# A change to a kernel

A Trainium2 kernel in raw Bass. Each change is traced through the code before it is run; then its result is given, and at the end why.

## The inputs

From the reference program:

~~~python
D_MODEL = 1024
BATCH = 1
SEQ = 1024
DEPTH = 1
PLE_DIM = 256
MIX_WIDTH = D_MODEL
POOL_WIDTH = MIX_WIDTH // 2
POOL_WINDOWS = (2, 4, 8, 16)
N_POOL_GROUPS = len(POOL_WINDOWS)
POOL_GROUP = POOL_WIDTH // N_POOL_GROUPS
HEAD_DIM = 64
ATTN_WIDTH = MIX_WIDTH - POOL_WIDTH
N_Q_HEADS = ATTN_WIDTH // HEAD_DIM
N_KV_HEADS = 2
GQA_GROUP = N_Q_HEADS // N_KV_HEADS
KV_WIDTH = N_KV_HEADS * HEAD_DIM
IN_WIDTH = POOL_WIDTH + ATTN_WIDTH + 2 * KV_WIDTH
WINDOW = 128
BLOCK = 128
D_FF = 4 * D_MODEL
LN_EPS = 1e-5
DEEPNORM_ALPHA = (2 * DEPTH) ** 0.25
DEEPNORM_BETA = (8 * DEPTH) ** -0.25
NEG_INF = -1e30
CHUNK = 64
N_PREV_CHUNKS = 8
BAND = (N_PREV_CHUNKS + 1) * CHUNK
H_A = 8
H_B = 8
W_A = H_A * HEAD_DIM
W_B = H_B * HEAD_DIM
W_MIX = W_A + W_B
W_IN = 3 * W_MIX
REL_CLIP = 128
SB_BLOCK = 128
D_FF_2 = 2816
CONV_WIDTH = 3
N_MOD = 6
EPS = 1e-6
_drawn_inputs = setup_inputs
def setup_inputs(seed=0):
    out = dict(first_inputs(seed))
    for name, value in second_inputs(seed + 1).items():
        if name != "x":
            out[name + "_2"] = value
    return out
def setup_inputs(seed=0):
    import zlib
    import numpy as np
    out = dict(_drawn_inputs(seed))
    spreads = {}
    factors = {'attn_sinks': 8.0, 'ln1_b': 2.676, 'b_ple_gate': 8.0, 'conv_b_2': 5.569}
    for name, (base, spread) in spreads.items():
        noise = np.random.default_rng([zlib.crc32(name.encode()), seed]).standard_normal(out[name].shape)
        drawn = base * np.exp(spread * noise) if base else spread * noise
        out[name] = __import__('jax').numpy.asarray(drawn.astype(out[name].dtype))
    for name, factor in factors.items():
        out[name] = (out[name] * factor).astype(out[name].dtype)
    return out
~~~

## The kernel

This version passes the check below. Parts that the changes do not touch are left out, as marked.

~~~python
import concourse.bass as bass
from concourse import mybir
from contextlib import ExitStack
F32 = mybir.dt.float32
F32R = mybir.dt.float32r
I32 = mybir.dt.int32
ALU = mybir.AluOpType
ACT = mybir.ActivationFunctionType
ds = bass.ds
P = 128
D = 1024
S = 1024
KT = D // P
RT = S // P
HB = 512
# ... lines 16 to 18 left out
QSCALE = 0.125
DFF = 4096
DFF2 = 2816
W1 = 2
WA = 5
# ... lines 24 to 36 left out
    table, unit, tile, chunk, loads = {}, 0, 0, 0, [0, 0]
    for name, n, units in SEGMENTS:
        rows, at = [], list(loads)
# ... lines 40 to 45 left out
        per = [at[0] - loads[0], at[1] - loads[1]]
# ... lines 47 to 53 left out
SEG = stream_table()
class Chain:
    def __init__(self, eng, sem):
        self.eng, self.sem, self.base, self.n, self.at = eng, sem, 0, 0, None
    def enter(self, i, per):
        self.base += self.n
        self.at, self.per, self.n = i, per, 0
    def leave(self, times):
        assert self.n == self.per, (self.n, self.per)
        self.base, self.at, self.n = self.base + times * self.per, None, 0
    def link(self, ins):
        ins.then_inc(self.sem, 1)
        self.n += 1
        if self.at is None:
            self.eng.wait_ge(self.sem, self.base + self.n)
        else:
# ... lines 70 to 77 stand in the diff
    out = out[0]
    ctx = ExitStack()
    with ctx:
        ctx.enter_context(nc.allow_non_contiguous_dma("per-feature vectors go to partitions"))
        def sem(name):
            return ctx.enter_context(nc.semaphore(name))
# ... lines 84 to 88 left out
        def place(name, shape, dt, at):
            return nc.alloc_sbuf_tensor_at(name, shape, dt, offset=at)
        KB = 1024
        R_T = region(64 * KB)
        R_A = region(32 * KB)
        R_H = region(32 * KB)
        R_M = region(32 * KB)
        R_S = region(20 * KB)
        R_W = region(10 * KB)
        R_B = region(26 * KB)
# ... lines 99 to 103 left out
        actT_hi = place("actT_hi", [P, KT, S], F32R, R_T)
        actT_lo = place("actT_lo", [P, KT, S], F32R, R_T + 32 * KB)
        acc = place("acc", [P, RT, D], F32, R_A)
        ypool = place("ypool", [P, 4, S], F32, R_A)
        o1 = place("o1", [P, RT, HB], F32, R_A + 16 * KB)
        hid_hi = place("hid_hi", [P, 4, S], F32R, R_H)
        hid_lo = place("hid_lo", [P, 4, S], F32R, R_H + 16 * KB)
        rows2 = place("rows2", [P, RT, D], F32, R_H)
# ... lines 112 to 124 stand in the diff
        evac = place("evac", [P, 2, S], F32, R_B)
        row_a = place("row_a", [P, D], F32, R_B + 8 * KB)
# ... lines 127 to 140 left out
        prob1 = place("prob1", [P, 2, 2 * P], F32, R_B + 8 * KB)
        pT1_hi = place("pT1_hi", [P, 2, 2 * P], F32R, R_B + 10 * KB)
        pT1_lo = place("pT1_lo", [P, 2, 2 * P], F32R, R_B + 12 * KB)
        NA = WA * P
        prob2 = place("prob2", [P, 2, NA], F32, R_B)
        pT2_hi = place("pT2_hi", [P, 2, NA], F32R, R_B + 5 * KB)
        pT2_lo = place("pT2_lo", [P, 2, NA], F32R, R_B + 10 * KB)
        bias2 = place("bias2", [P, 2, NA], F32, R_B + 15 * KB)
        bias_up = place("bias_up", [P, 2, NA], F32, R_B + 20 * KB)
        logit = place("logit", [P, 3, HB], F32, R_B)
# ... lines 151 to 159 left out
        ident = small("ident", [P, P])
# ... lines 161 to 192 left out
        wcnt_i = small("wcnt_i", [P, 16], I32)
# ... lines 194 to 199 stand in the diff
        w_ready = sem("w_ready")
        tile_done = sem("tile_done")
        m_rows = sem("m_rows")
        t_free = sem("t_free")
        x_used = sem("x_used")
        m_free = sem("m_free")
# ... lines 206 to 211 stand in the diff
        setup = sem("setup")
# ... lines 213 to 220 left out
        v_done = sem("v_done")
        s_done = sem("s_done")
        nm_ready = sem("nm_ready")
        p_ready = sem("p_ready")
        pt_done = sem("pt_done")
        pt_hi_s = sem("pt_hi_s")
        pt_lo_s = sem("pt_lo_s")
        pv_done = sem("pv_done")
# ... lines 229 to 238 left out
        o_done = sem("o_done")
# ... lines 240 to 262 left out
        bias_rdy = sem("bias_rdy")
        b_s = sem("b_s")
        b_l = sem("b_l")
# ... lines 266 to 273 left out
        b_pv = sem("b_pv")
# ... lines 275 to 279 left out
        TILE = {n: SEG[n]["tile"] for n in SEG}
        CH = {n: SEG[n]["chunk"] for n in SEG}
        UN = {n: SEG[n]["unit"] for n in SEG}
# ... lines 283 to 287 left out
        BSTEPS = [(hh, hf, kt) for hh in range(2) for hf in range(2) for kt in range(4 * hf + 3, -1, -1)]
        NB = len(BSTEPS)
# ... lines 290 to 295 stand in the diff
            w_in_t = w_in.rearrange("(k p) n -> p k n", p=P)
# ... lines 297 to 299 left out
            in2_t = w_in2.rearrange("(k p) n -> p k n", p=P)
            up_t = w_up.rearrange("(k p) n -> p k n", p=P)
            def raw_k(slot, a, b):
                return raw[:, slot, a * P:b * P].rearrange("p (k n) -> p k n", n=P)
# ... lines 304 to 329 left out
            with sp.Fori(0, SEG["ff"]["n"]) as i:
                for c, (u, slot, _, _) in enumerate(SEG["ff"]["rows"]):
# ... lines 332 to 334 left out
                    else:
                        sp.dma_start(raw[:, slot, 0:D], w_ff2[ds((i * 4 + (c - 4)) * P, P), :]).then_inc(raw_in[slot], 16)
            with sp.Fori(0, SEG["gate"]["n"]) as i:
                for c, (u, slot, _, _) in enumerate(SEG["gate"]["rows"]):
# ... lines 339 to 350 stand in the diff
            def up_units(name, i, i0):
                nh = sum(r_[0] == "S" for r_ in SEG[name]["rows"]) // 2
                for c, (u, slot, _, _) in enumerate(SEG[name]["rows"]):
                    room(name, None if isinstance(i, int) else i, c)
                    if u == "S":
                        col = i * (4 * P) + ((c // 2) * P + (c % 2) * DFF2 + i0 * 4 * P)
# ... lines 357 to 364 left out
        def _(pool):
# ... lines 366 to 404 left out
            def split(name, i, c):
                seg = SEG[name]
                u, slot, load, t = seg["rows"][c]
                g, size = UN[name] + c, (10 * P if name == "gate" else 8 * P)
                at = 0 if i is None else i
                def val(per, base):
                    return base if i is None else at * per + base
                pool.wait_ge(raw_in[slot], val(seg["per"][slot], load))
                if u == "M":
# ... lines 414 to 428 stand in the diff
                src = raw[:, slot, 0:size]
                nk = size // P
                pool.tensor_tensor(hi.rearrange("p (k n) -> p k n", n=P), src.rearrange("p (k n) -> p k n", n=P),
                                   ones[:, :].unsqueeze(1).to_broadcast([P, nk, P]), ALU.mult).then_inc(split_hi, 1)
# ... lines 433 to 438 stand in the diff
                else:
                    with pool.Fori(0, SEG[name]["n"]) as i:
# ... lines 441 to 443 left out
        def _(pe):
            pe.wait_ge(consts, 1)
            def passes(out_ap, a_hi, a_lo, b_hi, b_lo, start, stop, check=False):
                pe.matmul(out_ap, a_hi, b_hi, start=start, stop=False, skip_group_check=check)
                pe.matmul(out_ap, a_hi, b_lo, start=False, stop=False, skip_group_check=check)
                return pe.matmul(out_ap, a_lo, b_hi, start=False, stop=stop, skip_group_check=check)
# ... lines 450 to 466 left out
            def tile(i, per_u, u, per_t, t, rows=None):
                pe.wait_ge(w_ready, i * per_u + (u + 1))
                if not isinstance(i, int) or t + per_t * i >= 2:
                    pe.wait_ge(t_free, i * per_t + (t - 1))
                if rows is not None:
                    pe.wait_ge(m_free, i * 8 + rows)
                tile_mm(t % 2).then_inc(tile_done, 1)
# ... lines 474 to 489 left out
            def pool_mix(g):
# ... lines 491 to 494 left out
                for half in range(2):
                    last = passes(pt[:, half, :], pwr_hi[:, g, :], pwr_lo[:, g, :],
# ... lines 497 to 531 stand in the diff
                        last = passes(pt[:, hh, qt * 64:(qt + 1) * 64], pT_hi[:, s % 2, j * P:(j + 1) * P],
                                      pT_lo[:, s % 2, j * P:(j + 1) * P], v_hi[:, kt, 64 * hh:64 * hh + 64],
# ... lines 534 to 542 stand in the diff
                outputs(15)
            pe.wait_ge(tp_lo, TPJ["x"] + 16)
            for t in range(6):
                tile(0, 0, t, 0, t)
                if t == 5:
# ... lines 548 to 561 stand in the diff
                    pe.wait_ge(w_ready, u + 4 * c + 4)
                    for r in range(RT):
# ... lines 564 to 628 left out
                gate_back(i, 1)
# ... lines 630 to 640 stand in the diff
                    if hh:
                        pe.wait_ge(bias_cp, i * 4 + (2 * pp + hh))
                    for c0 in range(0, NA, HB):
                        c1 = min(c0 + HB, NA)
# ... lines 645 to 660 stand in the diff
                    hh, hf, kt = BSTEPS[s]
# ... lines 662 to 669 stand in the diff
                    _, n, co = bcols(hf, kt)
# ... lines 671 to 674 left out
                    last = pe.matmul(o, tri[:, which, :], sp_lo[:, s % 2, 0:n], start=False, stop=True,
                                     skip_group_check=True)
                    if sm is not None:
                        last.then_inc(sm, 1)
# ... lines 679 to 684 stand in the diff
                        last = passes(pt[:, hh, qt * 64:(qt + 1) * 64], wt_hi[:, s % 2, j * P:(j + 1) * P],
                                      wt_lo[:, s % 2, j * P:(j + 1) * P], v_hi[:, kt, 64 * hh:64 * hh + 64],
                                      v_lo[:, kt, 64 * hh:64 * hh + 64], s % 12 == 0 and j == 0, False, True)
                    last.then_inc(b_pv, 1)
                scores(0)
# ... lines 690 to 695 stand in the diff
                            sums_of(s - 2, 1, None)
                    if 1 <= s <= NB:
                        at(b_sp, s)
# ... lines 699 to 712 stand in the diff
            pe.wait_ge(gb_rows, 2)
# ... lines 714 to 732 left out
        def _(act):
# ... lines 734 to 769 left out
            def tile_out(i, per, t, buf, func=ACT.Copy, **kw):
                act.wait_ge(tile_done, i * per + (t + 1))
                if not isinstance(i, int) or t + per * i >= 2:
                    act.wait_ge(x_used, i * per + (t - 1))
                act.activation(buf[:, t % 2, :], pd[:, t % 2, :], func, **kw).then_inc(t_free, 1)
# ... lines 775 to 777 left out
            for t in range(5):
                tile_out(0, 0, t, evac_att)
                if t:
                    act.wait_ge(pool_mm, t)
# ... lines 782 to 788 stand in the diff
                    act.activation(prob[:, s % 2, 0:n], prob[:, s % 2, 0:n], ACT.Exp, bias=nmx[:, s:s + 1],
                                   accum_out=den[:, s:s + 1]).then_inc(p_ready, 1)
                def parts(s):
                    n = (min(s % 8, W - 1) + 1) * P
# ... lines 793 to 813 stand in the diff
            for g in range(4):
                act.activation(actT_hi[:, g, :], ypool[:, g, :], ACT.Copy).then_inc(yp_hi, 1)
# ... lines 816 to 854 left out
            def row_squares(n0):
# ... lines 856 to 858 left out
                act.wait_ge(sq_done, n0 + RT)
                act.activation(rms[:, 0:8], ssq[:, 0:8], ACT.Sqrt, bias=eps[:, 1:2], scale=1.0 / D)\
                    .then_inc(ss_done, 1)
# ... lines 862 to 890 stand in the diff
                    if s < NB:
                        n = cols(s)
# ... lines 893 to 899 stand in the diff
                        act.activation(logit[:, (s - 2) % 3, 0:n], logit[:, (s - 2) % 3, 0:n], ACT.Exp)\
                            .then_inc(b_w, 1)
                    if s < NB:
                        n = cols(s)
                        at(b_t, s + 1)
                        act.activation(soft[:, s % 2, 0:n], soft[:, s % 2, 0:n], ACT.Exp).then_inc(b_exp, 1)
# ... lines 906 to 917 stand in the diff
# ... lines 918 to 959 left out
        def _(dve):
            ch = Chain(dve, vchain)
            link = ch.link
            def split(hi, lo, src, sem_):
                link(dve.tensor_copy(hi, src))
                dve.tensor_tensor(lo, src, hi.bitcast(F32), ALU.subtract).then_inc(sem_, 1)
# ... lines 966 to 990 left out
            for g in range(4):
# ... lines 992 to 1005 left out
                dve.sem_inc(x_used, 1)
                if g:
# ... lines 1008 to 1027 stand in the diff
                    if sinks is None:
                        dve.tensor_scalar(nmx[:, s:s + 1], mx[:, s:s + 1], -1.0, None, ALU.mult)\
                            .then_inc(nm_ready, 1)
                    else:
                        h = sinks + 4 * (s // 8)
                        dve.tensor_scalar(nmx[:, s:s + 1], mx[:, s:s + 1], sink[:, h:h + 1], -1.0,
                                          ALU.max, ALU.mult).then_inc(nm_ready, 1)
# ... lines 1035 to 1047 stand in the diff
                    link(dve.tensor_tensor(den[:, :], den[:, :], sden[:, :], ALU.add))
                link(dve.reciprocal(rinv[:, :], den[:, :]))
                for hh in range(2):
                    last = dve.tensor_tensor(o_out(hh), pt[:, hh, :].rearrange("p (r c) -> p r c", c=64),
# ... lines 1052 to 1062 stand in the diff
                    .then_inc(yp_lo, 1)
# ... lines 1064 to 1162 left out
            def scaled_rows(n, rd):
                dve.wait_ge(ss_done, n)
                link(dve.reciprocal(rinv[:, 0:8], rms[:, 0:8]))
                for r in range(RT):
                    last = dve.tensor_scalar(rows2[:, r, :], acc[:, r, :], rinv[:, r:r + 1], None, ALU.mult)
# ... lines 1168 to 1196 stand in the diff
                    return n, co, kt >= 4 * hf, 2 + (hh * 2 + hf) % 2
                for s in range(NB + 2):
                    if s >= 2:
                        n, co, onto, bank = geo(s - 2)
                        lg = logit[:, (s - 2) % 3, 0:n]
                        at(b_c, s - 1)
                        ins = dve.tensor_tensor(lg, lg, pt[:, bank, co:co + n], ALU.subtract)
                        if onto:
                            link(ins)
                            ins = dve.tensor_tensor(lg[:, 0:P], lg[:, 0:P], drop[:, :], ALU.add)
# ... lines 1207 to 1221 left out
                    if s >= 2:
                        z = s - 2
# ... lines 1224 to 1240 stand in the diff
                col = 16 + n if n < 8 else 40 + n - 8
# ... lines 1242 to 1251 left out
            def gated_row(r, row_gate, gt, mf, sem_wait):
                sem_wait()
                dve.wait_ge(m_free, mf)
# ... lines 1255 to 1260 stand in the diff
                    gated_row(r, row_a, gated1, 8 * ch_ + r, lambda: dve.wait_ge(m_rows, 8 * ch_ + r + 1))
# ... lines 1262 to 1266 left out
            def up_tiles(name, i, nh):
                for j in range(nh):
                    dve.wait_ge(x_used, i * 8 + (TILE[name] + 2 * j))
                    for v in range(2):
# ... lines 1271 to 1278 left out
                        ins = dve.scalar_tensor_tensor(out=y[:, 2:S], in0=u[:, 0:S - 2], scalar=cw[:, 0, ds(f, 1)],
# ... lines 1280 to 1330 left out
~~~

## The check

Each version is built for the chip and then run in the instruction-level simulator with its race detector on. The run must end, and the outputs must be finite and agree with the reference within bounds. A version can fail by a data race, a semaphore race, a deadlock, NaN or inf, wrong values, a read of memory that it has not written, or a refusal by the build. The simulator fills memory that was never written with NaN and refuses most reads of bytes that still belong to an earlier tile.

## Change 1, to the kernel above

~~~diff
--- before.py
+++ after.py
@@ -70,8 +70,7 @@
             self.eng.wait_ge(self.sem, self.at * self.per + (self.base + self.n))
 def build(nc, x, p, w_in, w_pool, pool_scale, attn_sinks, w_out, ln1_g, ln1_b, w_ff1, w_ff2,
           ln2_g, ln2_b, w_ple, w_ple_gate, b_ple_gate, c_2, w_ada_2, b_ada_2, w_in_2, rel_rev,
-          g_a_2, g_b_2, w_out_2, w_up_2, conv_w_2, conv_b_2, w_down_2, final_g_2, out,
-          stop=99):
+          g_a_2, g_b_2, w_out_2, w_up_2, conv_w_2, conv_b_2, w_down_2, final_g_2, out):
     x, p, w_in, w_pool, w_out = x[0], p[0, 0], w_in[0], w_pool[0], w_out[0]
     w_ff1, w_ff2, w_ple, w_ple_gate = w_ff1[0], w_ff2[0], w_ple[0], w_ple_gate[0]
     w_ada, w_in2, w_out2, w_up, w_down = w_ada_2[0], w_in_2[0], w_out_2[0], w_up_2[0], w_down_2[0]
@@ -112,13 +111,16 @@
         p_rows = place("p_rows", [P, RT, 256], F32, R_H + 8 * KB)
         mv_hi = place("mv_hi", [P, 4, D], F32R, R_M)
         mv_lo = place("mv_lo", [P, 4, D], F32R, R_M + 16 * KB)
-        q_hi = place("q_hi", [P, S], F32R, R_M)
-        q_lo = place("q_lo", [P, S], F32R, R_M + 4 * KB)
-        k_hi = place("k_hi", [P, S], F32R, R_M + 8 * KB)
-        k_lo = place("k_lo", [P, S], F32R, R_M + 12 * KB)
-        v_hi = place("v_hi", [P, RT, P], F32R, R_M + 16 * KB)
-        v_lo = place("v_lo", [P, RT, P], F32R, R_M + 20 * KB)
+        def qkv_set(name, q_at, kv_at):
+            return dict(
+                q=(place(f"q_hi{name}", [P, S], F32R, q_at), place(f"q_lo{name}", [P, S], F32R, q_at + 4 * KB)),
+                k=(place(f"k_hi{name}", [P, S], F32R, kv_at), place(f"k_lo{name}", [P, S], F32R, kv_at + 4 * KB)),
+                v=(place(f"v_hi{name}", [P, RT, P], F32R, kv_at + 8 * KB),
+                   place(f"v_lo{name}", [P, RT, P], F32R, kv_at + 12 * KB)))
+        att1 = [qkv_set("1a", R_M, R_H + 8 * KB), qkv_set("1b", R_H + 24 * KB, R_H + 8 * KB)]
+        att2 = [qkv_set("2a", R_M, R_M + 8 * KB), qkv_set("2b", R_A, R_A + 8 * KB)]
         evac_att = place("evac_att", [P, 2, S], F32, R_M + 24 * KB)
+        v_cols = place("v_cols", [P, S], F32, R_A + 24 * KB)
         st_hi = place("st_hi", [P, 2, 10, P], F32R, R_S)
         st_lo = place("st_lo", [P, 2, 10, P], F32R, R_S + 10 * KB)
         raw = place("raw", [P, 2, 10 * P], F32, R_W)
@@ -194,6 +196,8 @@
         assert top[0] <= nc.sbuf_usable_end, top[0]
         pd = ctx.enter_context(nc.psum_tensor("pd", [P, 2, 2 * HB], F32))
         pt = ctx.enter_context(nc.psum_tensor("pt", [P, 4, HB], F32))
+        x_mid = nc.dram_tensor("x_mid", [S, D], F32).ap()
+        ptT = pt[:, 2:4, :].rearrange("p a b -> p (a b)")
         ext = nc.dram_tensor("rel_ext", [8, 768], F32)
         raw_in = [sem("raw_in0"), sem("raw_in1")]
         split_hi = sem("split_hi")
@@ -206,6 +210,11 @@
         tp_done = sem("tp_done")
         tp_hi = sem("tp_hi")
         tp_lo = sem("tp_lo")
+        jb_done = sem("jb_done")
+        jb_hi = sem("jb_hi")
+        jb_lo = sem("jb_lo")
+        mid_out = sem("mid_out")
+        mid_in = sem("mid_in")
         x_in = sem("x_in")
         x_back = [sem(f"x_back{r}") for r in range(RT)]
         consts = sem("consts")
@@ -290,6 +299,25 @@
         def bcols(hf, kt):
             q0 = max(kt * P, hf * HB)
             return q0, (hf + 1) * HB - q0, q0 - hf * HB
+        JOBS1 = [("Q", 0), ("Q", 1)]
+        JOBS2 = [("V", 0), ("V", 1), ("Q", 0), ("Q", 1), ("K", 0), ("K", 1), ("T", 0), ("T", 1)]
+        NJ1, NJ2, NL2 = len(JOBS1), len(JOBS2), 6
+        def job_plan(jobs, before, steps, total):
+            work = [(e, kind, half, k) for e, (kind, half) in enumerate(jobs) if kind != "T" for k in range(KT)]
+            parts = [[] for _ in range(total)]
+            rest = work[before:]
+            for g, w in enumerate(rest):
+                parts[g * steps // len(rest)].append(w)
+            for e, (kind, half) in enumerate(jobs):
+                if kind == "T":
+                    parts[total - 2 + half].append((e, kind, half, KT - 1))
+            return work[:before], parts
+        PLAN1 = job_plan(JOBS1, 0, 14, 16)
+        PLAN_A = job_plan(JOBS2, KT, 14, 16)
+        PLAN_B = job_plan(JOBS2, 0, 21, NB)
+        PLAN_ALONE = job_plan(JOBS2, 0, 14, 16)
+        def ended(part):
+            return [(e, kind, half) for e, kind, half, k in part if k == KT - 1]
         block = ctx.enter_context(nc.Block())
         @block.sync
         def _(sp):
@@ -339,12 +367,16 @@
                     room("gate", i, c)
                     sp.dma_start(raw_k(slot, 0, 8), gate_t[:, :, ds((i * 2 + c) * P, P)]).then_inc(raw_in[slot], 16)
                     sp.dma_start(raw_k(slot, 8, 10), ple_t[:, :, ds((i * 2 + c) * P, P)]).then_inc(raw_in[slot], 16)
+            sp.wait_ge(x_used, TILE["in2a"])
+            for r in range(RT):
+                sp.dma_start(x_mid[r * P:(r + 1) * P, :], acc[:, r, :]).then_inc(mid_out, 16)
             for name, base in (("in2a", 0), ("in2b", 1536)):
                 with sp.Fori(0, SEG[name]["n"]) as i:
                     for c, (u, slot, _, _) in enumerate(SEG[name]["rows"]):
+                        col = base + (c // 3) * P + (c + 2) % 3 * 512
+                        unit = in2_t[:, :, col:col + 3 * P][:, :, ds(i * (2 * P), P)]
                         room(name, i, c)
-                        col = i * (2 * P) + (base + (c // 3) * P + (c % 3) * 512)
-                        sp.dma_start(raw_k(slot, 0, 8), in2_t[:, :, ds(col, P)]).then_inc(raw_in[slot], 16)
+                        sp.dma_start(raw_k(slot, 0, 8), unit).then_inc(raw_in[slot], 16)
             for c, (u, slot, _, _) in enumerate(SEG["out2"]["rows"]):
                 room("out2", None, c)
                 sp.dma_start(raw[:, slot, 0:D], w_out2[c * P:(c + 1) * P, :]).then_inc(raw_in[slot], 16)
@@ -414,15 +446,20 @@
                     m = c - sum(r_[0] != "M" for r_ in seg["rows"])
                     j, ch = m % 4, CH[name] + m // 4
                     if name == "out" and m == 0:
-                        pool.wait_ge(pv_done, 64)
+                        pool.wait_ge(s_done, 48)
                     if name == "out2" and m == 0:
-                        pool.wait_ge(b_pv, 4 * NB)
+                        pool.wait_ge(b_pv, 3 * NB)
                     if j == 0 and ch > 0:
                         pool.wait_ge(m_rows, val(8, 8 * ch))
                     hi, lo = mv_hi[:, j, :], mv_lo[:, j, :]
                 else:
                     T = TILE[name] + t
-                    if i is not None or T >= 2:
+                    if name in ("in2a", "in2b"):
+                        w = T - TILE["in2a"] - 2
+                        pool.wait_ge(jb_done, val(2 * NJ2, 4 * NJ1 + NJ2 * (w // 3) + 2 * (w % 3) + 2))
+                    elif name == "in" and T >= 8:
+                        pool.wait_ge(jb_done, NJ1 * (T - 7))
+                    elif i is not None or T >= 2:
                         pool.wait_ge(tile_done, val(seg["tiles"], T - 1))
                     hi = st_hi[:, T % 2, 0:size // P, :].rearrange("p k n -> p (k n)")
                     lo = st_lo[:, T % 2, 0:size // P, :].rearrange("p k n -> p (k n)")
@@ -433,6 +470,8 @@
                 pool.wait_ge(split_hi, val(seg["units"], g + 1))
                 pool.tensor_tensor(lo, src, hi.bitcast(F32), ALU.subtract).then_inc(w_ready, 1)
             for name in order:
+                if name == "in2a":
+                    pool.wait_ge(tile_done, TILE["in2a"])
                 if SEG[name]["n"] == 1:
                     for c in range(SEG[name]["units"]):
                         split(name, None, c)
@@ -497,35 +536,77 @@
                                   d_hi[:, half * HB:(half + 1) * HB], d_lo[:, half * HB:(half + 1) * HB],
                                   True, True)
                 last.then_inc(pool_mm, 1)
-            def v_rows(t, n, i=0, per=0):
-                pe.wait_ge(t_free, i * 6 + (t + 1))
+            def v_rows(t):
+                pe.wait_ge(t_free, t + 1)
                 for r in range(RT):
                     last = pe.transpose(pt[:, 2 + r // 4, (r % 4) * P:(r % 4 + 1) * P],
                                         evac_att[:, t % 2, r * P:(r + 1) * P], ident[:, :])
                 last.then_inc(v_done, 1)
-            def soft_pair(W, prob, pT_hi, pT_lo, st, i=0, per=0):
+            def product(bank, slot, half, k):
+                return passes(pd[:, 0, bank * HB:(bank + 1) * HB], st_hi[:, slot, k, :], st_lo[:, slot, k, :],
+                              actT_hi[:, k, half * HB:(half + 1) * HB], actT_lo[:, k, half * HB:(half + 1) * HB],
+                              k == 0, k == KT - 1)
+            def jobs1(j, part):
+                for e, _, half, k in part:
+                    if k == 0:
+                        if half == 0:
+                            pe.wait_ge(w_ready, 7 + j)
+                        if j:
+                            pe.wait_ge(jb_lo, NJ1 * j + e - 1)
+                    last = product(half, j % 2, half, k)
+                    if k == KT - 1:
+                        last.then_inc(jb_done, 1)
+            def jobs2(i, q, part):
+                for e, kind, half, k in part:
+                    if k == 0 or kind == "T":
+                        if kind != "T" and half == 0:
+                            pe.wait_ge(w_ready, i * 6 + (UN["in2a"] + 3 * q + e // 2 + 1))
+                        if e in (2, 3):
+                            pe.wait_ge(jb_hi, i * (2 * NJ2) + (4 * NJ1 + NJ2 * q + e - 1))
+                        elif e < 2:
+                            pe.wait_ge(jb_lo, i * (2 * NL2) + (4 * NJ1 + NL2 * q + e - 1))
+                        else:
+                            pe.wait_ge(jb_lo, i * (2 * NL2) + (4 * NJ1 + NL2 * q + e - 3))
+                    if kind == "T":
+                        for r in range(4):
+                            last = pe.transpose(pd[:, 0, half * HB + r * P:half * HB + (r + 1) * P],
+                                                v_cols[:, (4 * half + r) * P:(4 * half + r + 1) * P], ident[:, :])
+                    else:
+                        last = product(half, (3 * q + e // 2) % 2, half, k)
+                    if k == KT - 1:
+                        last.then_inc(jb_done, 1)
+            def soft_pair(W, prob, pT_hi, pT_lo, kv, st, i, per, pair, qk_ready, v_ready, before, beside):
+                (q_hi, q_lo), (k_hi, k_lo), (v_hi, v_lo) = kv["q"], kv["k"], kv["v"]
                 def scores(s):
                     hh, qt = s // 8, s % 8
                     n = min(qt, W - 1) + 1
                     k0 = (qt - n + 1) * P
-                    if s >= 2:
-                        pe.wait_ge(pt_lo_s, i * per + (st + s - 1))
+                    if s >= 1:
+                        pe.wait_ge(nm_ready, i * per + (st + s))
+                    else:
+                        qk_ready()
                     b = slice(64 * hh, 64 * hh + 64)
                     for c0 in range(0, n * P, HB):
                         c1 = min(c0 + HB, n * P)
-                        last = passes(pd[:, s % 2, c0:c1], q_hi[b, qt * P:(qt + 1) * P],
+                        last = passes(pd[:, 1, c0:c1], q_hi[b, qt * P:(qt + 1) * P],
                                       q_lo[b, qt * P:(qt + 1) * P], k_hi[b, k0 + c0:k0 + c1],
                                       k_lo[b, k0 + c0:k0 + c1], True, True)
                     last.then_inc(s_done, 1)
                 def turn(s):
                     pe.wait_ge(p_ready, i * per + (st + s + 1))
+                    if s >= 1:
+                        pe.wait_ge(pt_lo_s, i * per + (st + s))
                     for j in range(min(s % 8, W - 1) + 1):
-                        last = pe.transpose(pd[:, s % 2, j * P:(j + 1) * P],
+                        last = pe.transpose(ptT[:, j * P:(j + 1) * P],
                                             prob[:, s % 2, j * P:(j + 1) * P], ident[:, :])
                     last.then_inc(pt_done, 1)
                 def outputs(s):
                     hh, qt = s // 8, s % 8
                     n = min(qt, W - 1) + 1
+                    if s == 0:
+                        v_ready()
+                        if st or pair:
+                            pe.wait_ge(o_done, i * 2 + pair)
                     pe.wait_ge(pt_lo_s, i * per + (st + s + 1))
                     for j in range(n):
                         kt = qt - n + 1 + j
@@ -534,9 +615,11 @@
                                       v_lo[:, kt, 64 * hh:64 * hh + 64], j == 0, j == n - 1)
                     last.then_inc(pv_done, 1)
                 scores(0)
+                before()
                 for s in range(16):
                     if s + 1 < 16:
                         scores(s + 1)
+                    beside(s)
                     turn(s)
                     if s:
                         outputs(s - 1)
@@ -548,14 +631,19 @@
                     pool_mix(3)
                 elif 1 <= t <= 3:
                     pool_mix(t - 1)
-            v_rows(5, 0)
+            v_rows(5)
+            pe.wait_ge(t_free, 6)
+            for part in PLAN1[1]:
+                jobs1(0, part)
+            def nothing(s=0):
+                pass
             for j in range(4):
-                if j:
-                    pe.wait_ge(x_used, 6 + j)
-                tile(0, 0, 6 + j, 0, 6 + j)
-                pe.wait_ge(x_used, 7 + j)
-                soft_pair(W1, prob1, pT1_hi, pT1_lo, 16 * j)
+                soft_pair(W1, prob1, pT1_hi, pT1_lo, att1[j % 2], 16 * j, 0, 0, j,
+                          lambda: pe.wait_ge(jb_lo, NJ1 * j + 2),
+                          lambda: pe.wait_ge(x_used, 6),
+                          nothing, lambda s: jobs1(j + 1, PLAN1[1][s]) if j < 3 else None)
             pe.wait_ge(o_done, 4)
+            pe.sem_inc(tile_done, 4)
             transposes("o1", o1, range(4))
             def out_chunks(ch, u, hi, lo, name, tiles):
                 for c in range(2):
@@ -630,11 +718,6 @@
             pe.wait_ge(row_rd, 1)
             transposes("m1", rows2, range(8))
             pe.wait_ge(tp_lo, TPJ["m1"] + 16)
-            def proj(name, i, pp):
-                for c in range(3):
-                    tile(i, 6, UN[name] + 3 * pp + c, 6, TILE[name] + 3 * pp + c)
-                v_rows(TILE[name] + 3 * pp + 2, 0, i)
-                pe.wait_ge(x_used, i * 6 + (TILE[name] + 3 * pp + 3))
             def bias_flip(i, pp):
                 pe.wait_ge(bias_in, i * 32 + (16 * pp + 16))
                 for hh in range(2):
@@ -645,16 +728,23 @@
                         last = pe.matmul(pt[:, 2 + c0 // HB, 0:c1 - c0], flip[:, :], bias_up[:, hh, c0:c1],
                                          start=True, stop=True)
                     last.then_inc(bias_mm, 1)
+            pe.wait_ge(t_free, TILE["in2a"])
+            for part in PLAN_ALONE[1]:
+                jobs2(0, 0, part)
+            def a_ready(i, pp, n):
+                pe.wait_ge(jb_lo, i * (2 * NL2) + (4 * NJ1 + NL2 * pp + n))
             with pe.Fori(0, 2) as i:
                 for pp in range(2):
-                    proj("in2a", i, pp)
-                    bias_flip(i, pp)
-                    pe.wait_ge(bias_rdy, i * 4 + (2 * pp + 2))
-                    soft_pair(WA, prob2, pT2_hi, pT2_lo, 64 + 16 * pp, i, 32)
-            def stick_pair(i, pp):
-                st, per = NB * pp, 2 * NB
+                    def before():
+                        jobs2(i, pp + 1, PLAN_A[0])
+                        bias_flip(i, pp)
+                    soft_pair(WA, prob2, pT2_hi, pT2_lo, att2[pp], 64 + 16 * pp, i, 32, 4 + pp,
+                              lambda: a_ready(i, pp, 4), lambda: a_ready(i, pp, 6),
+                              before, lambda s: jobs2(i, pp + 1, PLAN_A[1][s]))
+            def stick_pair(pair, kv):
+                (q_hi, q_lo), (k_hi, k_lo), (v_hi, v_lo) = kv["q"], kv["k"], kv["v"]
                 def at(sem_, n):
-                    pe.wait_ge(sem_, i * per + (st + n))
+                    pe.wait_ge(sem_, NB * pair + n)
                 def seg(s):
                     return BSTEPS[s][0] * 2 + BSTEPS[s][1]
                 def scores(s):
@@ -662,8 +752,10 @@
                     q0, n, _ = bcols(hf, kt)
                     if s >= 2:
                         at(b_l, s - 1)
+                    elif s == 0:
+                        pe.wait_ge(jb_lo, 4 * NJ1 + NL2 * (4 + pair) + 4)
                     b = slice(64 * hh, 64 * hh + 64)
-                    passes(pd[:, s % 2, 0:n], k_hi[b, kt * P:(kt + 1) * P], k_lo[b, kt * P:(kt + 1) * P],
+                    passes(pd[:, 1, (s % 2) * HB:(s % 2) * HB + n], k_hi[b, kt * P:(kt + 1) * P], k_lo[b, kt * P:(kt + 1) * P],
                            q_hi[b, q0:q0 + n], q_lo[b, q0:q0 + n], True, True).then_inc(b_s, 1)
                 def sums_of(s, which, sm):
                     hh, hf, kt = BSTEPS[s]
@@ -679,6 +771,9 @@
                 def outputs(s):
                     hh, hf, kt = BSTEPS[s]
                     q0, n, _ = bcols(hf, kt)
+                    if s == 0:
+                        pe.wait_ge(jb_lo, 4 * NJ1 + NL2 * (5 + pair))
+                        pe.wait_ge(o_done, 8 + pair)
                     at(b_ws, s + 1)
                     for j in range(n // P):
                         qt = q0 // P + j
@@ -690,6 +785,8 @@
                 for s in range(NB + 2):
                     if s + 1 < NB:
                         scores(s + 1)
+                    if s < NB and pair < 3:
+                        jobs2(0, 5 + pair, PLAN_B[1][s])
                     if 2 <= s:
                         at(b_sub, s - 1)
                         if s - 1 < NB and seg(s - 1) == seg(s - 2):
@@ -699,14 +796,13 @@
                         sums_of(s - 1, 0, b_c)
                     if 2 <= s:
                         outputs(s - 2)
-            with pe.Fori(0, 2) as i:
-                for pp in range(2):
-                    proj("in2b", i, pp)
-                    stick_pair(i, pp)
+            for pair in range(4):
+                stick_pair(pair, att2[pair % 2])
             for n in range(16):
                 pe.wait_ge(diag_rdy, n + 1)
                 if n == 0:
                     pe.wait_ge(o_done, 12)
+                    pe.sem_inc(tile_done, 24)
                 pe.matmul(pt[:, n // 4, (n % 4) * P:(n % 4 + 1) * P], ones[:, :], diag[:, :],
                           start=True, stop=True).then_inc(bc_mm, 1)
             pe.wait_ge(row_rd, 2)
@@ -782,7 +878,21 @@
                     act.activation(ypool[:, t - 1, :], pt[:, 0:2, :].rearrange("p a b -> p (a b)"), ACT.Copy,
                                    scale=pscale[:, t - 1:t]).then_inc(pool_out, 1)
             tile_out(0, 0, 5, evac_att)
-            def soft_pair(prob, pT_hi, W, st, sinks, i=0, per=0):
+            def job_hi(i, n, kv, ends):
+                for e, kind, half in ends:
+                    act.wait_ge(jb_done, i * (2 * NJ2) + (n + e + 1))
+                    src = pd[:, 0, half * HB:(half + 1) * HB]
+                    cols = slice(half * HB, (half + 1) * HB)
+                    if kind == "V":
+                        act.activation(v_cols[:, cols], src, ACT.Copy).then_inc(jb_hi, 1)
+                    elif kind == "T":
+                        act.activation(kv["v"][0][:, 4 * half:4 * half + 4, :].rearrange("p a b -> p (a b)"),
+                                       src, ACT.Copy).then_inc(jb_hi, 1)
+                    elif kind == "Q":
+                        act.activation(kv["q"][0][:, cols], src, ACT.Copy, scale=QSCALE).then_inc(jb_hi, 1)
+                    else:
+                        act.activation(kv["k"][0][:, cols], src, ACT.Copy).then_inc(jb_hi, 1)
+            def soft_pair(prob, pT_hi, W, st, sinks, i, per, jobs):
                 def exps(s):
                     n = (min(s % 8, W - 1) + 1) * P
                     act.wait_ge(nm_ready, i * per + (st + s + 1))
@@ -793,21 +903,28 @@
                     act.wait_ge(pt_done, i * per + (st + s + 1))
                     if s >= 2:
                         act.wait_ge(pv_done, i * per + (st + s - 1))
-                    act.activation(pT_hi[:, s % 2, 0:n], pd[:, s % 2, 0:n], ACT.Copy).then_inc(pt_hi_s, 1)
+                    act.activation(pT_hi[:, s % 2, 0:n], ptT[:, 0:n], ACT.Copy).then_inc(pt_hi_s, 1)
                 for s in range(16):
                     exps(s)
                     if s:
                         parts(s - 1)
+                        jobs(s - 1)
                 parts(15)
+                jobs(15)
                 if sinks is not None:
                     for hh in range(2):
                         h = sinks + 4 * hh
                         act.activation(sden[:, 8 * hh:8 * hh + 8], nmx[:, 8 * hh:8 * hh + 8], ACT.Exp,
                                        bias=sink[:, h:h + 1]).then_inc(sink_e, 1)
+            for part in PLAN1[1]:
+                job_hi(0, 0, att1[0], ended(part))
             for j in range(4):
-                tile_out(0, 0, 6 + j, evac_att, scale=QSCALE)
-                soft_pair(prob1, pT1_hi, W1, 16 * j, j)
+                if j:
+                    act.wait_ge(o_done, j)
+                soft_pair(prob1, pT1_hi, W1, 16 * j, j, 0, 0,
+                          lambda s: job_hi(0, NJ1 * (j + 1), att1[(j + 1) % 2], ended(PLAN1[1][s])) if j < 3 else None)
             act.wait_ge(o_done, 4)
+            act.sem_inc(t_free, 4)
             act.dma_start(row_a[:, :], spread(ln1_g, 0, D)).then_inc(gb_in, 16)
             act.dma_start(row_b[:, :], spread(ln1_b, 0, D)).then_inc(gb_in, 16)
             act.wait_ge(tile_done, 10)
@@ -862,29 +979,29 @@
             act.wait_ge(x_used, TILE["in2a"])
             row_squares(0)
             tp_scaled("m1", lambda k: modT[:, 8 + k:9 + k], lambda k: modT[:, k:k + 1])
-            def proj_out(name, i, pp):
-                t = TILE[name] + 3 * pp
-                tile_out(i, 6, t, evac_att, scale=QSCALE)
-                tile_out(i, 6, t + 1, evac_att)
-                tile_out(i, 6, t + 2, evac_att)
             rel_ap = rel_rev
             act.dma_start(ext.ap()[:, 511:767], rel_ap[:, 0:256]).then_inc(ext_in, 16)
             act.dma_start(ext.ap()[:, 0:511].unsqueeze(2), bass.AP(rel_rev.tensor, 0, [[257, 8], [0, 511], [1, 1]])).then_inc(ext_in, 16)
             act.wait_ge(ext_in, 32)
+            act.wait_ge(mid_out, 16 * RT)
+            for part in PLAN_ALONE[1]:
+                job_hi(0, 4 * NJ1, att2[0], ended(part))
             with act.Fori(0, 2) as i:
                 for pp in range(2):
+                    def jobs(part):
+                        job_hi(i, 4 * NJ1 + NJ2 * (pp + 1), att2[(pp + 1) % 2], ended(part))
+                    act.wait_ge(o_done, i * 2 + (4 + pp))
                     act.dma_start(bias_up[:, :, :], bass.AP(ext, i * (4 * 768) + 2 * pp * 768,
                                                             [[1, P], [768, 2], [1, NA]])).then_inc(bias_in, 16)
-                    proj_out("in2a", i, pp)
+                    jobs(PLAN_A[0])
                     for hh in range(2):
                         act.wait_ge(bias_mm, i * 4 + (2 * pp + hh + 1))
                         act.activation(bias2[:, hh, :], pt[:, 2:4, :].rearrange("p a b -> p (a b)")[:, 0:NA],
                                        ACT.Copy).then_inc(bias_cp, 1)
-                    soft_pair(prob2, pT2_hi, WA, 64 + 16 * pp, None, i, 32)
-            def stick_pair(i, pp):
-                st, per = NB * pp, 2 * NB
+                    soft_pair(prob2, pT2_hi, WA, 64 + 16 * pp, None, i, 32, lambda s: jobs(PLAN_A[1][s]))
+            def stick_pair(pair):
                 def at(sem_, n):
-                    act.wait_ge(sem_, i * per + (st + n))
+                    act.wait_ge(sem_, NB * pair + n)
                 def cols(s):
                     return bcols(*BSTEPS[s][1:])[1]
                 for s in range(NB + 2):
@@ -893,7 +1010,8 @@
                         at(b_s, s + 1)
                         if s >= 3:
                             at(b_ws, s - 2)
-                        act.activation(logit[:, s % 3, 0:n], pd[:, s % 2, 0:n], ACT.Copy).then_inc(b_l, 1)
+                        act.activation(logit[:, s % 3, 0:n], pd[:, 1, (s % 2) * HB:(s % 2) * HB + n], ACT.Copy)\
+                            .then_inc(b_l, 1)
                     if s >= 2:
                         at(b_sub, s - 1)
                         n = cols(s - 2)
@@ -906,12 +1024,15 @@
                         at(b_exp, s + 1)
                         act.activation(soft[:, s % 2, 0:n], soft[:, s % 2, 0:n], ACT.Ln, bias=1.0)\
                             .then_inc(b_ln, 1)
+                    if 1 <= s <= NB and pair < 3:
+                        job_hi(0, 4 * NJ1 + NJ2 * (5 + pair), att2[(pair + 1) % 2], ended(PLAN_B[1][s - 1]))
             act.preload_act_table_set("natural_log_exp_and_others")
-            with act.Fori(0, 2) as i:
-                for pp in range(2):
-                    proj_out("in2b", i, pp)
-                    stick_pair(i, pp)
+            for pair in range(4):
+                act.wait_ge(o_done, 8 + pair)
+                stick_pair(pair)
             act.wait_ge(o_done, 12)
+            act.sem_inc(t_free, 24)
+            act.dma_start(acc[:, :, :], x_mid.rearrange("(r p) n -> p r n", p=P)).then_inc(mid_in, 16)
             for n in range(16):
                 r, h = n // 2, n % 2
                 if n >= 2:
@@ -1008,20 +1129,35 @@
                     dve.wait_ge(pool_mm, g)
                 split(d_hi[:, :], d_lo[:, :], src, d_ready)
             dve.wait_ge(t_free, 5)
-            split(k_hi[:, :], k_lo[:, :], evac_att[:, 0, :], x_used)
-            def v_split(i, n, per):
-                dve.wait_ge(v_done, i * per + n)
-                split(v_hi[:, :, :].rearrange("p a b -> p (a b)"), v_lo[:, :, :].rearrange("p a b -> p (a b)"),
-                      pt[:, 2:4, :].rearrange("p a b -> p (a b)"), x_used)
-            v_split(0, 1, 0)
-            def soft_pair(prob, pT_hi, pT_lo, W, bias_ap, st, sinks, o_out, i=0, per=0):
+            split(att1[0]["k"][0][:, :], att1[0]["k"][1][:, :], evac_att[:, 0, :], x_used)
+            dve.wait_ge(v_done, 1)
+            split(att1[0]["v"][0][:, :, :].rearrange("p a b -> p (a b)"),
+                  att1[0]["v"][1][:, :, :].rearrange("p a b -> p (a b)"), ptT[:, :], x_used)
+            def job_lo(i, n, kv, ends):
+                for e, kind, half in ends:
+                    if kind == "V":
+                        continue
+                    dve.wait_ge(jb_hi, i * (2 * NJ2) + (n + e + 1))
+                    src = pd[:, 0, half * HB:(half + 1) * HB]
+                    cols = slice(half * HB, (half + 1) * HB)
+                    if kind == "Q":
+                        hi, lo = kv["q"]
+                        dve.scalar_tensor_tensor(out=lo[:, cols], in0=src, scalar=QSCALE, in1=hi[:, cols].bitcast(F32),
+                                                 op0=ALU.mult, op1=ALU.subtract).then_inc(jb_lo, 1)
+                    elif kind == "K":
+                        hi, lo = kv["k"]
+                        dve.tensor_tensor(lo[:, cols], src, hi[:, cols].bitcast(F32), ALU.subtract).then_inc(jb_lo, 1)
+                    else:
+                        hi, lo = (t_[:, 4 * half:4 * half + 4, :].rearrange("p a b -> p (a b)") for t_ in kv["v"])
+                        dve.tensor_tensor(lo, src, hi.bitcast(F32), ALU.subtract).then_inc(jb_lo, 1)
+            def soft_pair(prob, pT_hi, pT_lo, W, bias_ap, st, sinks, o_out, i, per, jobs):
                 def top(s):
                     n = (min(s % 8, W - 1) + 1) * P
                     dve.wait_ge(s_done, i * per + (st + s + 1))
                     if s >= 2:
                         dve.wait_ge(pt_done, i * per + (st + s - 1))
                     dve.memset(nmx[:, s:s + 1], 0.0)
-                    link(dve.tensor_tensor_reduce(out=prob[:, s % 2, 0:n], in0=pd[:, s % 2, :][:, 0:n],
+                    link(dve.tensor_tensor_reduce(out=prob[:, s % 2, 0:n], in0=pd[:, 1, 0:n],
                                                   in1=bias_ap(s // 8)[:, W * P - n:W * P], scale=1.0,
                                                   scalar=-3e38, op0=ALU.add, op1=ALU.max,
                                                   accum_out=mx[:, s:s + 1]))
@@ -1035,13 +1171,15 @@
                 def low(s):
                     n = (min(s % 8, W - 1) + 1) * P
                     dve.wait_ge(pt_hi_s, i * per + (st + s + 1))
-                    dve.tensor_tensor(pT_lo[:, s % 2, 0:n], pd[:, s % 2, 0:n], pT_hi[:, s % 2, 0:n].bitcast(F32),
+                    dve.tensor_tensor(pT_lo[:, s % 2, 0:n], ptT[:, 0:n], pT_hi[:, s % 2, 0:n].bitcast(F32),
                                       ALU.subtract).then_inc(pt_lo_s, 1)
                 for s in range(16):
                     top(s)
                     if s:
                         low(s - 1)
+                        jobs(s - 1)
                 low(15)
+                jobs(15)
                 dve.wait_ge(pv_done, i * per + (st + 16))
                 if sinks is not None:
                     dve.wait_ge(sink_e, 2 * (sinks + 1))
@@ -1052,11 +1190,14 @@
                                              rinv[:, 8 * hh:8 * hh + 8].unsqueeze(2).to_broadcast([P, 8, 64]),
                                              ALU.mult)
                 last.then_inc(o_done, 1)
+            for part in PLAN1[1]:
+                job_lo(0, 0, att1[0], ended(part))
             for j in range(4):
-                dve.wait_ge(t_free, 7 + j)
-                split(q_hi[:, :], q_lo[:, :], evac_att[:, j % 2, :], x_used)
                 soft_pair(prob1, pT1_hi, pT1_lo, W1, lambda hh: bias1[:, j + 4 * hh, :], 16 * j, j,
-                          lambda hh: o1[:, :, (j + 4 * hh) * 64:(j + 4 * hh + 1) * 64])
+                          lambda hh: o1[:, :, (j + 4 * hh) * 64:(j + 4 * hh + 1) * 64], 0, 0,
+                          lambda s: job_lo(0, NJ1 * (j + 1), att1[(j + 1) % 2], ended(PLAN1[1][s]))
+                          if j < 3 else None)
+            dve.sem_inc(x_used, 4)
             for g in range(4):
                 dve.wait_ge(yp_hi, g + 1)
                 dve.tensor_tensor(actT_lo[:, g, :], ypool[:, g, :], actT_hi[:, g, :].bitcast(F32), ALU.subtract)\
@@ -1168,29 +1309,25 @@
                 last.then_inc(row_rd, 1)
             scaled_rows(1, 1)
             tp_lo_scaled("m1")
-            def proj_split(name, i, pp, nv):
-                t = TILE[name] + 3 * pp
-                for n, (hi, lo) in enumerate(((q_hi, q_lo), (k_hi, k_lo))):
-                    dve.wait_ge(t_free, i * 6 + (t + n + 1))
-                    split(hi[:, :], lo[:, :], evac_att[:, (t + n) % 2, :], x_used)
-                v_split(i, nv + pp, 2)
             def rows_of(i, col):
                 return rows2[:, :, ds(i * 256 + col, 64)]
+            for part in PLAN_ALONE[1]:
+                job_lo(0, 4 * NJ1, att2[0], ended(part))
             with dve.Fori(0, 2) as i:
-                ch.enter(i, 2 * (3 + 16 + 1))
+                ch.enter(i, 2 * (16 + 1))
                 for pp in range(2):
-                    proj_split("in2a", i, pp, 2)
                     dve.wait_ge(bias_cp, i * 4 + (2 * pp + 2))
                     dve.memset(bias2[0:64, :, 576:640], -BIG).then_inc(bias_rdy, 1)
                     dve.memset(bias2[64:128, :, 0:64], -BIG).then_inc(bias_rdy, 1)
                     dve.wait_ge(bias_rdy, i * 4 + (2 * pp + 2))
                     soft_pair(prob2, pT2_hi, pT2_lo, WA, lambda hh: bias2[:, hh, :], 64 + 16 * pp, None,
-                              lambda hh: rows_of(i, (2 * pp + hh) * 64), i, 32)
+                              lambda hh: rows_of(i, (2 * pp + hh) * 64), i, 32,
+                              lambda s: job_lo(i, 4 * NJ1 + NJ2 * (pp + 1), att2[(pp + 1) % 2],
+                                               ended(PLAN_A[1][s])))
             ch.leave(2)
-            def stick_pair(i, pp):
-                st, per = NB * pp, 2 * NB
+            def stick_pair(pair):
                 def at(sem_, n):
-                    dve.wait_ge(sem_, i * per + (st + n))
+                    dve.wait_ge(sem_, NB * pair + n)
                 def geo(s):
                     hh, hf, kt = BSTEPS[s]
                     _, n, co = bcols(hf, kt)
@@ -1224,17 +1361,16 @@
                         n = geo(z)[0]
                         at(b_w, z + 1)
                         split(wt_hi[:, z % 2, 0:n], wt_lo[:, z % 2, 0:n], logit[:, z % 3, 0:n], b_ws)
+                    if 1 <= s <= NB and pair < 3:
+                        job_lo(0, 4 * NJ1 + NJ2 * (5 + pair), att2[(pair + 1) % 2], ended(PLAN_B[1][s - 1]))
                 at(b_pv, NB)
                 for hh in range(2):
-                    last = dve.tensor_copy(rows_of(i, HB + (2 * pp + hh) * 64),
+                    last = dve.tensor_copy(rows_of(0, HB + (2 * pair + hh) * 64),
                                            pt[:, hh, :].rearrange("p (r c) -> p r c", c=64))
                 last.then_inc(o_done, 1)
-            with dve.Fori(0, 2) as i:
-                ch.enter(i, 2 * (3 + 24 * 3 + 16 * 2))
-                for pp in range(2):
-                    proj_split("in2b", i, pp, 6)
-                    stick_pair(i, pp)
-            ch.leave(2)
+            for pair in range(4):
+                stick_pair(pair)
+            dve.sem_inc(x_used, 24)
             for n in range(16):
                 if n:
                     dve.wait_ge(bc_mm, n)
@@ -1255,6 +1391,7 @@
                 link(dve.tensor_tensor(gt[:, :], pdr(r), row_gate[:, :], ALU.mult))
                 dve.tensor_tensor(acc[:, r, :], acc[:, r, :], gt[:, :], ALU.add).then_inc(m_free, 1)
             dve.wait_ge(gb_rows, 2)
+            dve.wait_ge(mid_in, 16)
             for c in range(2):
                 for r in range(RT):
                     ch_ = CH["out2"] + c
~~~

### Trace

1. Hunks in order.
- `stop` parameter dropped.
- SBUF: `att1` sets (q at R_M or R_H+24K, k/v shared at R_H+8K), `att2` sets (R_M, and R_A with q at R_A, k/v at R_A+8K), `v_cols` at R_A+24K.
- DRAM `x_mid`, PSUM view `ptT` = `pt` banks 2 and 3, semaphores `jb_*`, `mid_*`.
- Job plans.
- sp: spill of `acc`, new unit order V,Q,K.
- pool: waits on `jb_done`, `s_done`, `b_pv`.
- pe: `jobs1`, `jobs2`, scores into `pd[:,1]`, transposes into `ptT`, catch-up `sem_inc`s.
- act, dve: `job_hi`, `job_lo`, changed soft and stick pairs, `mid_in` reload.

2. Plans. JOBS1 has 16 items over 14 steps: part index g*14//16, so item 7 (Q0 end) is in part 6 and item 15 in part 13. PLAN_A: 48 items, 8 done before (V0), the other 40 over 14 steps, T0 and T1 in parts 14 and 15. PLAN_B: 48 over 21, T in parts NB-2 and NB-1 = 22, 23 (BSTEPS has 2*(4+8)=24). Each job ends at k=7, and T carries k=KT-1, so `ended` sees all 8.

3. Layout of `att1`. R_H is 32 KB; k/v cover R_H+8K to +24K, and set 1b's q covers +24K to +32K. Is anything live there? `hid_*` and `rows2` come later, but `p_rows` is [P,RT,256] F32 = 8 KB at R_H+8K. The attention follows `pe.wait_ge(tp_lo, TPJ["x"] + 16)`; where `p_rows` is loaded and read stands in left-out lines. Set 1a's k write follows `t_free` 5, which follows PE tiles issued after that wait. What lives at R_H+0..8K is not touched. Not decidable further.

4. `att1` k/v are written once; 1b's q is separate, so only q alternates. Q job for pair j+1 writes set (j+1)%2, last used by pair j-1. ACT waits `o_done` j before pair j's exps; its first job in pair j is at s=6. DVE itself issued pair j-1's `o_done` after `pv_done`. Closed for both writers.

5. `evac_att` R_M+24K against `mv` (R_M to +32K): pool's first "out" M-split waits `s_done` 48, which is the end of pair 2's scores. `mv_hi` covers R_M to +16K and `mv_lo` +16K to +32K. Pair 3 uses set 1b, q at R_H+24K, k/v at R_H. Set 1a's q at R_M was last read by pair 2's scores, hence 48. Evacuation tiles were read by v_rows and the k split earlier; DVE's k split precedes its pair work, which 48 implies. No write to set 1a occurs in pair 3, since j<3 gates jobs. Closed.

6. "out2": `b_pv` 3*NB = 72. Pair 3 uses att2[1] in R_A; att2[0] in R_M covers +0 to +24K, last read by pair 2. `b_pv` 72 is PE's last output of pair 2. Q/K/T jobs during pair 2 write att2[1], V jobs `v_cols`. Closed.

7. R_A: att2[1] is R_A to +24K, `v_cols` +24K to +28K, over `acc` (32 KB). sp waits `x_used` TILE["in2a"] then spills `acc` into `x_mid`. Does DVE write `acc` after that count? `row_squares(0)` on ACT and `scaled_rows` on DVE read `acc`. ACT waits `mid_out` 128 before the first job; that covers the spill. DVE's `scaled_rows` reads of `acc` against ACT's first `v_cols` write: the write waits `jb_done`, from PE, which waited `tp_lo` TPJ["m1"]+16, transposes after `row_rd`. `row_rd` 1 comes from the last `scaled_rows`. ACT's own reads in `row_squares` come before `sq_done`/`ss_done`. Closed. `job_lo` writes att2[0] in R_M first, where `mv` for ff and similar was last read by PE before; `m1` transposes come later on PE.

8. Reload: `act.dma_start(acc...)` after `o_done` 12. All pair 3 reads of att2[1] by PE precede `pv`, so `b_pv` then `o_done`. DVE waits `mid_in` 16 before the gated rows. `x_mid` writes were complete by `mid_out`. Closed. rows2 in R_H holds outputs, unaffected.

9. Pool ring for "in": T≥8 waits `jb_done` 2*(T-7): T=8 reuses slot 0 of tile 6 (pair 0's Q), jb 2. T=6 waits tile_done 5; T=7 waits 6, and PE increments only 6 of these itself. PE's `jobs1` waits `w_ready` 7+j and slot `j % 2`: unit 6 in slot 0. Good. Then `tile_done` jumps 6→10 by `sem_inc(tile_done,4)`.

10. That `sem_inc` comes from the PE sequencer while earlier matmul increments may be in flight. Is it a race? The last tile's increment (5) was awaited through `t_free` 6 on PE. For the 24 case, all tiles before were awaited via `t_free` TILE["in2a"]. ACT's `t_free` +4 follows `o_done` 4, DVE's `x_used` +4 follows its own work. DVE split increments `x_used` (v split, count 6) complete before PE waits `x_used` 6. But DVE `x_used`+24 at the end likewise follows `b_pv`. Closed.

11. Pool for in2: w = T-TILE-2; w≥0 waits base 8 + 8*(w//3)+2*(w%3)+2, units V,Q,K matching jobs e/2. For w=0: jb 10 = V0,V1 done. For w=3: 18. In the loop each `i` adds 6 units, `val(16, ...)` matches 2*NJ2. At segment start w=-2: 8+8*(-1)+2*(1)+2 = 4 (since -2//3=-1, -2%3=1); w=-1: 8-8+4+2=6. Both are already met, and `tile_done` TILE["in2a"] guards the slots. in2b: T−TILE is 12 more, w=10 gives 8+24+2+2=36; unit 10 is pair 3's Q: 8+24+4=36. Good. Each segment has 12 tiles, i adds 16 per 6 units.

12. Pair numbering on PE: in the Fori, i=0..1, pp=0..1, q=pp+1 with `i*6` and `jb` base 8+8q+16i. PLAN_B uses q=5+pair. Slot (3q+e//2)%2; i adds 6 units, parity unchanged. TILE["in2a"] parity must match: in has 10 tiles and earlier segments decide; TILE of ff and others is unseen. The old `tile` used t%2 with the whole-pair count; `product` assumes TILE["in2a"] even. Out 2*? The "gate"/"ff" counts (ff 4 per trip, n=8) look even, but the definitions are left out.

13. `jobs2` waits. pd bank 0/1 of `pd[:,0]` shared by half. e=2 (Q0) waits jb_hi base+1: V0 evacuated; e=3 waits base+2. e<2 waits jb_lo base+6q+e-1: e=0 needs base-1, i.e. all but T1 of the previous pair, which frees bank 0; e=1 needs T1. e=4 waits jb_lo +1 (Q0), e=6 +3 (K0), e=7 +4. For q=0, 8-1=7 after `jobs1`. T reads `v_cols`, written by V0,V1 `job_hi`; jb_hi +2 was waited at e=3. V0 of the next pair overwrites `v_cols` by ACT after jb_done of V0, PE-ordered after T1 issue; in-order matmul completion holds. Closed.

14. The before phase: `jobs2(i,pp+1,PLAN_A[0])` issues V0 only; ACT does `jobs(PLAN_A[0])`. DVE skips V. Its e=0 needs jb_lo of the previous pair's T0, done in DVE's `jobs(14)`. Then `bias_flip` writes `pt[2:4]`: previous pair's `ptT` reads (low 15)? `scores`(0) is first; `qk_ready` waits a_ready 4 only. PE's previous `outputs(15)` waited pt_lo_s, covering low 15. For the first pair, v-T results are in pd, and earlier `pt` uses precede. ACT's `bias_up` DMA waits `o_done`. Then the first `turn` writes `ptT` after ACT's bias copy: p_ready comes from nm_ready, after `bias_cp` on DVE. Closed. `bias_up` overlap R_B+20K with the remainder is unchanged.

15. scores(s) waits nm_ready st+s, meaning `top(s-1)` finished reading `pd[:,1]`. nm_ready follows the linked reduce. scores(0) of the next pair: PE previously waited p_ready for s=15, which follows. n*P up to 640 spans banks 0 and 1 of pd[:,1]; c0 cut at HB. The stick pair's first score after soft: same. stick scores(s) wait b_l s-1; scores(0),(1) of pair p+1 follow b_l through b_sub waits. 

16. Kv overwrite by jobs during pair p: writes att2[(p+1)%2], read by pair p-1. ACT waits `o_done` before. Stick job at pair waits 8+pair. PE output wait `o_done` 8+pair and in soft `i*2+pair` = 4+pp+2i protects pt[0:2]. For j=0, st=0 and pair=0 skip, x_used 6 instead. Stick's `sums_of` writes pt banks 2/3 before s==0 output: last `ptT` reads awaited by outputs(15). Pair-to-pair: b_sub/`at(b_c)` readers; `seg` waits within; across pairs sums at s-1=0 on bank 2, last read of hh=1,hf=1 bank 3, bank 2 earlier. Closed.

17. `seg` col for a DMA: `in2_t[:, :, col:col+3*P][:, :, ds(i*2P,P)]`, c//3=0,1; i=1 starts 256, ends 384 = 3P. The bound at base 1536+128+1024+384=3072: within W_IN 3072. (c+2)%3 gives V,Q,K. Good.

18. Chain: `ch.enter(i, 2*(16+1))`: top's link 16 + reciprocal 1; split links removed, `job_lo` has none. sinks None skips the den add. Matches 17. Stick pairs unrolled with at None, counts follow. DVE `job_lo` in a stick step comes after work, ACT similarly; PE issues jobs2 for step s before `b_sub` waits. DVE at s does part s-1; could DVE at s wait for a job PE reaches later? PE at step s has part s issued; needs jb_lo for an earlier job ended in an earlier part, served by s'+1. Job e=4 start needs Q0 lo; with 48/21 ≈2.3 items a part, Q0 ends item 23 in part 10, K0 starts item 32 in part 14. T parts 22,23: K1 ends item 47, part 20; T0 needs jb_lo +3. V0 of q=6 follows a whole pair. Closed.

19. `job_lo` reads hi through jb_hi; QSCALE 0.125 is exact, so lo = q*0.125 − hi. One PSUM input each. ACT and DVE share no bank at once with PE: product k==0 waits jb_lo. pd[:,0] bank vs V: jb_hi. `d_ready`/`pool_mm` use pt earlier.

20. The heaviest risk: set writes over left-out tenants and slot parity. No printed line breaks ordering. The riskiest new access is the spill of `acc` under att2[1], closed by `act.wait_ge(mid_out, 16 * RT)` and `dve.wait_ge(mid_in, 16)`. The forecast is a pass, with residual doubt over unseen lines.

Verdict before the run: it passes the check (chance of passing: 69 in 100).

### Result

The version read memory that it had not written, or went out of bounds.

~~~text
RuntimeError: Attempt to read data for sbuf tensor k_hi1b_68 (id: 25) accessed memory that's potentially conflicting with
  - k_hi1a_62 (line 89, 
~~~

## Trying a fix

The message says that a read of `k_hi1b_68` (id 25) met bytes that conflict with `k_hi1a_62`; line 89 belongs to that second tensor, and the rest is cut. `qkv_set` places separate k and v tensors for both `att1` sets at `R_H + 8 * KB`. Only `att1[0]["k"]` and `att1[0]["v"]` are written, by the two DVE splits, and `JOBS1` holds only Q jobs. Pair 1 takes `att1[1]`, so its scores read `k_hi1b`, a tensor never written, over bytes owned by `k_hi1a`. Step 4 counted the shared bytes as one tensor. The `att1` line set this off. The second set must hold the first set's k and v handles and place only its own q. That also mends `k_lo1b`, `v_hi1b` and `v_lo1b`. Both `att2` sets get Q, K and T jobs and need nothing.

~~~diff
--- before.py
+++ after.py
@@ -118,5 +118,7 @@
                 v=(place(f"v_hi{name}", [P, RT, P], F32R, kv_at + 8 * KB),
                    place(f"v_lo{name}", [P, RT, P], F32R, kv_at + 12 * KB)))
-        att1 = [qkv_set("1a", R_M, R_H + 8 * KB), qkv_set("1b", R_H + 24 * KB, R_H + 8 * KB)]
+        att1 = [qkv_set("1a", R_M, R_H + 8 * KB)]
+        att1.append(dict(att1[0], q=(place("q_hi1b", [P, S], F32R, R_H + 24 * KB),
+                                     place("q_lo1b", [P, S], F32R, R_H + 28 * KB))))
         att2 = [qkv_set("2a", R_M, R_M + 8 * KB), qkv_set("2b", R_A, R_A + 8 * KB)]
         evac_att = place("evac_att", [P, 2, S], F32, R_M + 24 * KB)
~~~

Pairs 1 and 3 now read k and v through the handles that the splits wrote, at unchanged addresses, so the ownership conflict has no source left. The q pair of the second set fills `R_H + 24 * KB` to the end of the 32 KB region. No wait or count changes. What remains is a fault hidden behind the early stop: a left-out tenant of `R_H`, the catch-up increments, or the parity of `TILE["in2a"]`. A pass is more likely than not. Chance of passing: 77 in 100.

The patched version passed the check.

The run confirms that one set of k and v handles serves both `att1` entries and that no second fault shows. The patch only quiets the check: addresses, instructions and waits stay as they were, and the program does the same as before. It gives up no overlap and no part of the change. The patched version was not run on a chip.

## Why change 1 failed

The rule comes from the check's description: most reads of bytes that still belong to an earlier tile are refused. Ownership goes with the tensor that wrote the bytes, not with the address. Before the change one set of k and v names served both writer and readers.

By the code the aliases have the same offset, shape and dtype, and k and v are written once before any pair reads them. The refused read would therefore fetch the right values on a chip (not run).

The trace in hindsight. Step 4 went wrong: "`att1` k/v are written once; 1b's q is separate, so only q alternates." It holds the deciding fact, one write, but goes by address alone, although `qkv_set` places all six tensors on each call.

Step 1 already called the k and v of the two sets "shared at R_H+8K", which is true of the bytes but not of the tensors. Step 5 repeated the assumption with "Pair 3 uses set 1b, q at R_H+24K, k/v at R_H", and its address is also off: k and v start at `R_H + 8 * KB`. No step asked who writes k under set 1b's name before pair 1 reads it. Setting the two DVE splits and `JOBS1` beside `att1[j % 2]` in PE's loop would have answered that no one does.

Step 20 weighed ordering, slot parity and left-out tenants, and its forecast of a pass left ownership out. It put the remaining doubt on unseen lines, although the lines that decide are printed. The recounts of steps 2 and 17 hold.

To carry over. When a change places a second named tensor over an existing one so that both should share data, check that the bytes are written under the second name before it is read; equal address, shape and dtype do not satisfy a simulator that tracks ownership by tensor.
